# A change to a kernel

A Trainium2 kernel in raw Bass. Each change is traced through the code before it is run; then its result is given, and at the end why.

## The inputs

From the reference program:

~~~python
D_MODEL = 1024
BATCH = 1
SEQ = 128
DEPTH = 1
DEC_BATCH = 1
DEC_SEQ = 128
PAST_LEN = 128
GRID_W = 64
D_S5 = 768
S5_H = 16
N_S5_GROUPS = D_S5 // S5_H
S5_STATE = 64
D_FNET = D_MODEL - D_S5
N_FNET_GROUPS = 4
FNET_GW = D_FNET // N_FNET_GROUPS
N_EXPERTS = 32
TOP_K = 4
D_FF = D_MODEL
SWIGLU_LIMIT = 7.0
SWIGLU_ALPHA = 1.702
RMS_EPS = 1e-6
DT_MIN = 1e-3
DT_MAX = 1e-1
POS_TEMP = 10000.0
kernel_name = 'hymba_s5_fnet_moe_diffusion_step'
_drawn_inputs = setup_inputs
def setup_inputs(seed: int = 0) -> dict:
    key = jax.random.key(seed)
    ks = jax.random.split(key, 32)
    f32 = jnp.float32
    def nrm(k, shape, scale):
        return scale * jax.random.normal(k, shape, f32)
    G, P, H, E, D = N_S5_GROUPS, S5_STATE, S5_H, N_EXPERTS, D_MODEL
    lam_im = jnp.broadcast_to(jnp.pi * jnp.arange(P, dtype=f32), (DEPTH, 2, G, P)) + nrm(ks[7], (DEPTH, 2, G, P), 0.01)
    return {
        'x_prompt': nrm(ks[0], (BATCH, SEQ, D), 1.0),
        'x_sample': nrm(ks[1], (DEC_BATCH, DEC_SEQ, D), 1.0),
        'c': nrm(ks[2], (DEC_BATCH, D), 1.0),
        'state_s5_re': nrm(ks[3], (DEC_BATCH, DEPTH, 2, G, P), 0.3),
        'state_s5_im': nrm(ks[4], (DEC_BATCH, DEPTH, 2, G, P), 0.3),
        'c_ctx': nrm(ks[5], (D,), 1.0),
        'w_ada': nrm(ks[6], (DEPTH, D, 6 * D), D ** -0.5),
        'b_ada': nrm(ks[8], (DEPTH, 6 * D), 0.01),
        'norm1_g': 1.0 + nrm(ks[9], (DEPTH, D), 0.02),
        'w_in': nrm(ks[10], (DEPTH, D, D), D ** -0.5),
        's5_lam_re': -0.5 + nrm(ks[11], (DEPTH, 2, G, P), 0.01),
        's5_lam_im': lam_im,
        's5_log_dt': jax.random.uniform(ks[12], (DEPTH, 2, G), f32, math.log(DT_MIN), math.log(DT_MAX)),
        's5_b_re': nrm(ks[13], (DEPTH, 2, G, P, H), (2 * H) ** -0.5),
        's5_b_im': nrm(ks[14], (DEPTH, 2, G, P, H), (2 * H) ** -0.5),
        's5_c_re': nrm(ks[15], (DEPTH, 2, G, H, P), (2 * P) ** -0.5),
        's5_c_im': nrm(ks[16], (DEPTH, 2, G, H, P), (2 * P) ** -0.5),
        's5_d': nrm(ks[17], (DEPTH, D_S5), 1.0),
        's5_w_glu': nrm(ks[18], (DEPTH, D_S5, D_S5), D_S5 ** -0.5),
        'w_fnet': nrm(ks[19], (DEPTH, N_FNET_GROUPS, FNET_GW, FNET_GW), FNET_GW ** -0.5),
        'w_out': nrm(ks[20], (DEPTH, D, D), D ** -0.5),
        'norm2_g': 1.0 + nrm(ks[21], (DEPTH, D), 0.02),
        'w_router': nrm(ks[22], (DEPTH, D, E), D ** -0.5),
        'b_router': nrm(ks[23], (DEPTH, E), 0.01),
        'w_gate': nrm(ks[24], (DEPTH, E, D, D_FF), D ** -0.5),
        'b_gate': nrm(ks[25], (DEPTH, E, D_FF), 0.01),
        'w_up': nrm(ks[26], (DEPTH, E, D, D_FF), D ** -0.5),
        'b_up': nrm(ks[27], (DEPTH, E, D_FF), 0.01),
        'w_down': nrm(ks[28], (DEPTH, E, D_FF, D), D_FF ** -0.5),
        'b_down': nrm(ks[29], (DEPTH, E, D), 0.01),
        'norm_f_g': 1.0 + nrm(ks[30], (D,), 0.02),
    }
def setup_inputs(seed=0):
    import zlib
    import numpy as np
    out = dict(_drawn_inputs(seed))
    spreads = {}
    factors = {'s5_lam_re': 3.835,
     'b_router': 3.139,
     'b_gate': 8.0,
     'b_up': 8.0,
     'b_down': 8.0,
     'norm_f_g': 2.764}
    for name, (base, spread) in spreads.items():
        noise = np.random.default_rng([zlib.crc32(name.encode()), seed]).standard_normal(out[name].shape)
        drawn = base * np.exp(spread * noise) if base else spread * noise
        out[name] = __import__('jax').numpy.asarray(drawn.astype(out[name].dtype))
    for name, factor in factors.items():
        out[name] = (out[name] * factor).astype(out[name].dtype)
    return out
~~~

## The kernel

This version passes the check below. Parts that the changes do not touch are left out, as marked.

~~~python
import math
from contextlib import ExitStack
import numpy as np
import concourse.bass as bass
from concourse import mybir
F32 = mybir.dt.float32
BF16 = mybir.dt.bfloat16
I32 = mybir.dt.int32
ALU = mybir.AluOpType
ACT = mybir.ActivationFunctionType
AX = mybir.AxisListType
P = 128
D = 1024
L = 128
KD = D // P
CH = 4
NC = L // CH
G = 48
# ... lines 19 to 27 left out
NRT = NR + 1
HALF = 512
QU = D // 4
MODW = 256
# ... lines 32 to 60 left out
    tt = CH * (r % NC) + r // NC
# ... lines 62 to 76 left out
def position_table():
    t = np.arange(L)
    q = D // 4
# ... lines 80 to 84 left out
    return token_rows(np.zeros((L, D), np.float32), lat)
def token_rows(ctx, lat):
    a = np.stack([ctx, lat]).reshape(2, NC, 2, 2, D)
    return a.transpose(3, 0, 1, 2, 4).reshape(P, 2 * D)
# ... lines 89 to 92 left out
def laid_out(x):
# ... lines 94 to 102 left out
    rows = np.concatenate([x['b_ada'][0].reshape(6, 4, MODW), x['norm1_g'][0].reshape(1, 4, MODW),
# ... lines 104 to 107 left out
    w_ada = x['w_ada'][0].reshape(2, 4, P, 6, D).transpose(3, 0, 2, 1, 4).reshape(6, 2, P, 4 * D)
# ... lines 109 to 111 left out
    down = x['w_down'].reshape(1, NE, 4, P, 2, D).transpose(0, 1, 3, 2, 4, 5).reshape(1, NE, D, D)
    return [("constants", constant_tile(x['w_fnet'])), ("positions", position_table()),
            ("tokens", token_rows(x['x_prompt'][0], x['x_sample'][0])), ("params", params), ("b", bt), ("c", ct),
            ("rows", rows), ("skip", skip.reshape(2, HS, NP * HS)), ("w_ada", w_ada), ("w_in5", by_partition(x['w_in'][0][:, :DS5], KD)),
# ... lines 116 to 120 left out
def build(nc, cst_d, pos_d, x_d, params_d, b_d, c_d, rows_d, skip_d, w_ada, w_in5, w_inf, w_glu, w_out, biases, w_router,
          b_router, w_gate, w_up, w_down, norm_f_g, y_rows, new_re, new_im):
    ctx = ExitStack()
    with ctx:
        BASE = 128 + SCRATCH
        SLOT = 4 * D * 4
        RING = BASE
        A_OFF = RING + 3 * SLOT
# ... lines 129 to 133 left out
        X_OFF = RING + 11 * SLOT
        HT_OFF = X_OFF + 8192
        F_OFF = RING + NSLOT * SLOT
        def at(name, off, shape, dt=F32):
            n = int(np.prod(shape[1:])) * (2 if dt == BF16 else 4)
            assert off + n <= 229344, name
            return nc.alloc_sbuf_tensor_at(name, shape, dt, offset=off)
        ring = [at(f"ring{i}", RING + i * SLOT, [P, 4, D]) for i in range(NSLOT)]
        HOME = (((9, 10), (5, 6), (3, 4)), ((7, 8), (1, 2), (11, 0)))
        pairs = {a: at(f"pair{a}", RING + a * SLOT, [P, KD, D]) for a in (1, 3, 5, 7, 9)}
        spare = at("spare", D_OFF, [P, 4, D])
        spare_c = at("spare_c", C_OFF, [P, 4, D])
# ... lines 146 to 148 left out
        pos = at("pos", B_OFF + 12288, [P, 2, D])
        h_tok = at("h_tok", B_OFF + 12288, [P, 2, D])
# ... lines 151 to 154 left out
        braw = at("braw", B_OFF, [NE, 3, D])
        bias_mid = (at("bias_mid0", B_OFF + 19968, [NE, 2, D], BF16), at("bias_mid1", D_OFF, [NE, 1, D], BF16))
# ... lines 157 to 161 left out
        w5 = at("w5", RING, [P, KD, DS5])
        wfn = at("wfn", RING + KD * DS5 * 4, [P, KD, D - DS5])
        rb = at("rb", RING, [P, 3, D])
        h_mid = at("h_mid", RING + 12288, [P, D])
# ... lines 166 to 168 left out
        wout = at("wout", RING + SLOT, [P, NCT, D])
        wout_f = (at("wout_f0", F_OFF + 8192, [P, D]), at("wout_f1", HT_OFF, [P, D]))
        U = at("U", U_OFF, [P, NP, TC])
        scan_p = at("scan_p", U_OFF + 6144, [P, 2, 2 * G])
        x_tok = at("x_tok", X_OFF, [P, 2, D])
# ... lines 174 to 186 left out
        h2 = at("h2", F_OFF, [P, 2, D])
        Bt = at("Bt", F_OFF + 8192, [P, 2, G, HS])
        bias3 = at("bias3", F_OFF + 8192, [96, 3, D], BF16)
        CO = F_OFF + 8192 + 6144
        cst = at("cst", CO, [P, CW])
        CB = CO + _C["triu"][0] * 4
        otmp = at("otmp", CO + _C["ccbd"][0] * 4, [P, HALF])
        selT = at("selT", CB, [P, 2 * P])
        Xs = at("Xs", CB + 1024, [P, QU])
# ... lines 196 to 199 left out
        MD = CO + CW * 4
        mod = at("mod", MD, [P, 6 * MODW])
        gcl = at("gcl", MD, [P, QU])
        acts = at("acts", MD, [P, QU])
        sgm = at("sgm", MD + 1024, [P, QU])
        upc = at("upc", MD + 2048, [P, QU])
        actT = at("actT", MD + 3072, [P, 2, P])
        ys = at("ys", MD + 4096, [P, QU])
# ... lines 208 to 212 left out
        GA = MD + 6 * MODW * 4
# ... lines 214 to 224 left out
        cnt = at("cnt", GA + 1888, [NE, 8])
        cmp = at("cmp", GA + 1920, [NE, 68])
        tbl = at("tbl", GA + 2208, [1, 168], I32)
        brt_f = at("brt_f", GA + 3008, [1, 68])
        full_rounds = at("full_rounds", GA + 3296, [NE, 8])
        rsm = at("rsm", GA + 3328, [P, 2, 2])
        cs = at("cs", GA + 3584, [P, 46])
        ss = at("ss", GA + 3584 + 192, [P, 8])
        wrt = at("wrt", GA + 3584 + 224, [P, KD, NE])
        gate2 = (at("gate2_ctx", MD + 5 * 1024, [P, QU]), at("gate2_lat", GA + 3584 + 224, [P, QU]))
        g2x = at("g2x", GA, [P, QU])
        slot_w = at("slot_w", GA + 1024, [P, 2])
# ... lines 237 to 243 stand in the diff
        ps = ctx.enter_context(nc.psum_tensor("ps", [P, 8, HALF], F32))
        S = {}
        def sem(name):
            if name not in S:
                S[name] = ctx.enter_context(nc.semaphore(name))
            return S[name]
        N_T = 10
        NB = 5
        STAGES = (("hT", (1, 2)), ("m1T", (7,)), ("hTb", (3, 4)), ("gt0a", (2, 3)), ("m1Tb", (7,)), ("gt0b", (4, 6)), ("su", (5,)),
                  ("gt0c", (2, 3)), ("u0", (0, 1)), ("u1a", (4,)), ("gt1", (2, 3, 6, 2, 3, 6)), ("u1b", (5,)),
                  ("U", (0, 1, 2)), ("loc", (3, 4, 0, 1, 2, 3, 4, 0, 1, 2, 3, 4)), ("m12", (0,)), ("uf", (1,)), ("Z", (2, 3)), ("K", (4, 0, 1, 2)), ("yf", (3,)), ("rb0", (2, 3, 4, 6)), ("rb1", (2, 3, 4, 6)), ("y", (4, 6, 7)),
                  ("zT", (4, 6, 7)), ("glu", (4, 6, 7)), ("fin", (5,)), ("g2", (4,)), ("o", (0, 1, 2)), ("xT0", (5, 6)), ("lg0", (4,)), ("xT1", (5,)),
                  ("o3", (3,)), ("xT2", (6, 4)), ("lg1", (7,)), ("rk", (5,)), ("cu", (7,)), ("tb", (7,)))
        first, bank_of, turn_of, uses = {}, [], [], [0] * 8
        for n_, k_ in STAGES:
            first[n_] = len(bank_of)
            for i_ in range(k_ if isinstance(k_, int) else len(k_)):
                b_ = len(bank_of) % NB if isinstance(k_, int) else k_[i_]
                bank_of.append(b_)
                turn_of.append(uses[b_])
                uses[b_] += 1
        bank_full = sem("bank_full")
        bank_drained = [sem(f"bank_drained{b}") for b in range(8)]
        def bank(stage, i=0):
            return ps[:, bank_of[first[stage] + i], :]
        def claim(pe, stage, i=0):
            n = first[stage] + i
            if turn_of[n]:
                pe.wait_ge(bank_drained[bank_of[n]], turn_of[n])
            return bank(stage, i)
        def filled(eng, stage, i=0):
            eng.wait_ge(bank_full, first[stage] + i + 1)
            return bank(stage, i)
        def drained(ins, stage, i=0):
            ins.then_inc(bank_drained[bank_of[first[stage] + i]], 1)
# ... lines 279 to 287 stand in the diff
        EARLY = (((1, 0), 2), ((1, 1), SPARE), ((0, 0), SPARE_C), ((0, 1), 2), ((2, 0), 2), ((2, 1), 0), ((3, 0), 2), ((3, 1), 0),
                 ((4, 0), 2), ((4, 1), 1), ((5, 0), 0), ((5, 1), 2))
        early_home, early_turn, seen = {}, {}, [0] * 5
        for u_, h_ in EARLY:
            early_home[u_], early_turn[u_] = h_, seen[h_]
            seen[h_] += 1
        early_in = [sem(f"early_in{i}") for i in range(5)]
        early_used = [sem(f"early_used{i}") for i in range(5)]
        def early_tile(unit):
            h = early_home[unit]
            return spare if h == SPARE else spare_c if h == SPARE_C else ring[h]
        def early_wait(eng, unit):
            eng.wait_ge(early_in[early_home[unit]], 16 * (early_turn[unit] + 1))
            return early_tile(unit)
        def mod_bank(j):
            b, col = ((5, 0), (7, 0), (6, 0), (6, 1), (7, 0), (5, 0))[j]
            return ps[:, b, col * MODW:(col + 1) * MODW]
        block = ctx.enter_context(nc.Block())
        def store_tokens(eng, tau):
            eng.dma_start(y_rows[tau], yo[:, tau, :]).then_inc(sem("y_out"), 16)
# ... lines 308 to 330 left out
        def _(sp):
# ... lines 332 to 341 left out
            load(x_tok[:, :, :].rearrange("p t d -> p (t d)"), x_d, "x_in")
# ... lines 343 to 369 left out
            for k in range(2):
                load(wout_f[k][:, :], w_out[:, (NCT + k) * D:(NCT + k + 1) * D], "wout_f_in")
# ... lines 372 to 388 left out
            load(wout[:, :, :].rearrange("p k c -> p (k c)"), w_out[:, 0:NCT * D], "wout_in")
# ... lines 390 to 409 left out
            sp.wait_ge(sem("x2_seeded"), 4)
# ... lines 411 to 437 left out
            sp.wait_ge(unit_used[3], done)
            load_matrix(w_down[0, NE - 2], 0, 2)
            done = rounds_before(NE - 2)
            for m in range(2):
                sp.wait_ge(unit_used[m], done)
                load_matrix(W3[m][0, NE - 1], 1, m)
            sp.wait_ge(unit_used[2], done)
            load_half(w_down[0, NE - 1], 1, 0)
            sp.wait_ge(unit_used[0], rounds_before(NE - 1))
            load(gfs[:, :], norm_f_g, "gainf_in")
            sp.wait_ge(unit_used[3], done)
            for k in range(4):
# ... lines 450 to 456 stand in the diff
            kb, r, g2 = i // 4, i // 2 % 2, i % 2
            at0, rows = g2 * G + 16 * kb, slice(64 * d, 64 * d + 64)
            chunks = b[rows].rearrange("p (c x) -> p c x", x=16)
            return copy(SL[rows, 1:NC + 1, r, at0:at0 + 16], chunks[:, ::-1, :] if d else chunks)
        def uc_out(copy, b, tau, n, jj):
            return copy(uc[:, 24 * n:24 * n + 24, 2 * tau + jj, :],
                        b[64 * jj:64 * jj + 64, 0:384].rearrange("p (g h) -> p g h", h=HS))
        def zt_out(copy, b, kb):
            return copy(zT[:, 2 * kb:2 * kb + 2, :].rearrange("p g (j x) -> p j g x", j=CH),
                        b.rearrange("p (j g x) -> p j g x", j=CH, g=2))
        def one_stream(a, s):
            return a.rearrange("p (a s c) -> p a s c", s=2, c=NC)[:, :, s, :]
        def state_rows(copy, t, d):
            rows = slice(64 * d, 64 * d + 64)
            chunks = slice(NC - 1 - t, NC - 5 - t if t < NC - 4 else None, -1) if d else slice(t, t + 4)
            return copy(SC[rows, :, :, :, :].rearrange("p r g k (s c) -> p (r g k s) c", c=NC)[:, :, chunks],
                        SL[rows, t:t + 4, :, :].rearrange("p t r x -> p (r x) t"))
# ... lines 474 to 478 left out
        def _(pool):
# ... lines 480 to 486 left out
            for g2 in range(2):
                r0 = 64 * g2 + 32
                pool.tensor_tensor(KK[r0:r0 + 16, 0, :, :], KK[r0:r0 + 16, 0, :, :], skip[r0:r0 + 16, :, :], ALU.add)\
# ... lines 490 to 504 left out
            for tau in range(2):
                if tau:
                    pool.wait_ge(sem("h2_ready"), 2)
                    for b_ in range(2):
                        h = slice(b_ * HALF, (b_ + 1) * HALF)
                        pool.wait_ge(sem("x2_ready"), 3 + 2 * b_)
                        pool.tensor_tensor(h_mid[:, h], x_tok[:, tau, h], rb[:, 2, h], ALU.mult).then_inc(sem("hg_ready"), 1)
                else:
                    pool.wait_ge(sem("x2_ready"), 2)
                    pool.tensor_tensor(h_mid[:, :], x_tok[:, tau, :], rb[:, 2, :], ALU.mult).then_inc(sem("hg_ready"), 1)
                    for b_ in range(2):
                        pool.wait_ge(sem("hr_ready"), 2)
                        h = slice(b_ * HALF, (b_ + 1) * HALF)
                        pool.tensor_tensor(by_k(tau, b_), natural(h_mid[:, h]), natural(rb[:, 1, h]), ALU.add)\
                            .then_inc(sem("h2_ready"), 1)
            pool.memset(ys[:, :], 0.0).then_inc(sem("ys_ready"), 1)
            pool.wait_ge(sem("tables"), 1)
            pool.memset(selT[:, :], 0.0).then_inc(sem("selT_ready"), 2)
        @block.tensor
        def _(pe):
# ... lines 525 to 530 left out
            def mod_half(j, b_, ks=range(4)):
                out = mod_bank(j)
                w = early_wait(pe, (j, b_))
                for k in ks:
                    kk = 4 * b_ + k
                    for q in range(4):
                        ins = pe.matmul(out[32 * q:32 * q + 32, :], cs[:, 2 * kk:2 * kk + 32],
                                        w[:, k, q * MODW:(q + 1) * MODW], start=(kk == 0), stop=(kk == 7 and j == 1),
                                        skip_group_check=True)
# ... lines 540 to 548 left out
                for q in range(4):
                    ins = pe.matmul(out[32 * q:32 * q + 32, :], ident[:, 32 * q:32 * q + 32], mod[:, j * MODW:(j + 1) * MODW],
                                    start=False, stop=True, skip_group_check=True)
# ... lines 552 to 582 left out
            def project(n, tau, b, ready):
                for k in range(KD):
# ... lines 585 to 588 left out
                    ins = pe.matmul(b[:, 0:384], hT[:, k, tau * P:(tau + 1) * P], w5[:, k, n * 384:(n + 1) * 384],
                                    start=(k == 0), stop=(n == 1 and k == KD - 1), skip_group_check=True)
# ... lines 591 to 606 left out
            for kk in range(2):
                for q in range(4):
                    k = 2 * q + kk
                    ins = pe.matmul(b[32 * q:32 * q + 32, 0:384], shift_cols[:, 2 * k:2 * k + 32], w5[:, k, 0:384],
                                    start=(kk == 0), stop=(kk == 1), skip_group_check=True)
# ... lines 612 to 616 left out
            for tau in range(2):
                full(pe.matmul(u0[tau][:, 0:384], C("ssel"), shift_u[:, :], start=False, stop=True, skip_group_check=True))
# ... lines 619 to 636 left out
            for kb in range(3):
                for r in range(2):
                    banks = [claim(pe, "loc", 4 * kb + 2 * r + g2) for g2 in range(2)]
                    for n in range(8):
                        k = 8 * kb + n
                        for g2 in range(2):
                            rows = slice(64 * g2, 64 * g2 + 64)
                            o = banks[g2].rearrange("p (c n s) -> p n s c", n=8, s=2)
                            ins = pe.matmul(o[:, n], GT[rows, r, k, :], U[rows, k, :].rearrange("p (s c) -> p s c", c=NC),
# ... lines 646 to 693 left out
            def spread_row(j, stage, col):
                for q in range(4):
                    rows = slice(32 * q, 32 * q + 32)
                    ins = pe.matmul(bank(stage, q)[:, col:col + MODW], C("ssel", rows), mod[rows, j * MODW:(j + 1) * MODW],
                                    start=True, stop=True, skip_group_check=True)
# ... lines 699 to 706 left out
            def project_out(b, tau, dh, ks, last_k):
                for k in ks:
                    w = wout_f[k - NCT] if k >= NCT else wout[:, k, :]
                    ins = pe.matmul(b, ycT[:, k, tau * P:(tau + 1) * P], w[:, dh * HALF:(dh + 1) * HALF],
                                    start=(k == NCT), stop=(k == last_k), skip_group_check=True)
# ... lines 712 to 722 left out
            turn_rows(ps[:, 7, 0:256], 3)
            turn_rows(ps[:, 7, 256:512], 4).then_inc(sem("mT_full"), 1)
# ... lines 725 to 732 left out
            for k in range(KD):
                pe.matmul(ps[0:2, 5, 0:NE], modT2[:, 0, k, :], wrt[:, k, :], start=(k == 0), stop=False, skip_group_check=True)
            pe.matmul(ps[0:2, 5, 0:NE], C("ones", slice(0, 1))[:, 0:2], brt[:, :], start=False, stop=True,
                      skip_group_check=True).then_inc(sem("lgr_full"), 1)
# ... lines 737 to 739 left out
            for kb in range(3):
                b = claim(pe, "y", kb)
                for kk in range(8):
                    k = 8 * kb + kk
                    for g2 in range(2):
                        rows = slice(64 * g2, 64 * g2 + 64)
                        ins = pe.matmul(b[rows, kk * 64:(kk + 1) * 64], U[rows, k, :], T[rows, :, k, :],
                                        start=(kk == 0), stop=False, skip_group_check=True)
            pe.wait_ge(sem("lgr_ready"), 2)
            pe.matmul(ps[:, 5, 256:256 + NE + 2], C("ssel", slice(0, 2)), lgr[:, :], start=True, stop=True)\
                .then_inc(sem("lgc_full"), 1)
            pe.wait_ge(sem("states_laid"), NC // 2)
            for kb in range(3):
                b = bank("y", kb)
                for kk in range(8):
                    k = 8 * kb + kk
                    for r in range(2):
                        for g2 in range(2):
                            g = 2 * k + g2
                            ins = pe.matmul(b[64 * g2:64 * g2 + 64, kk * 64:(kk + 1) * 64],
                                            SC[:, r, g2, k, :], ca[:, r, 1:5, g, :],
                                            start=False, stop=(r == 1), skip_group_check=True)
# ... lines 762 to 786 left out
            for st in range(2):
                for q in range(4):
                    one_row = ident[:, 32 * q + st:32 * q + st + 1].broadcast_to([P, 32])
                    ins = pe.matmul(b[32 * q:32 * q + 32, st * QU:(st + 1) * QU], one_row, mod[:, 5 * MODW:6 * MODW],
                                    start=True, stop=True, skip_group_check=True)
            full(ins)
            pe.wait_ge(sem("wout_in"), 16)
            def turn_x2(b, tau, i):
                for n in range(4):
                    kt = 4 * i + n
                    ins = tr(b[:, n * P:(n + 1) * P], x_tok[:, tau, kt * P:(kt + 1) * P])
# ... lines 798 to 824 left out
            pe.matmul(rk[:, 0:NE], C("triu"), gt[:, 0, :], start=True, stop=True, skip_group_check=True)
            pe.matmul(rk[:, NE:2 * NE], C("ones"), gt[:, 0, :], start=False, stop=False, skip_group_check=True)
            pe.matmul(rk[0:NE, 64:65], gt[:, 0, :], C("ones")[:, 0:1], start=False, stop=False, skip_group_check=True)
            x2 = [claim(pe, "xT2", i) for i in range(2)]
            for i in range(2):
                pe.wait_ge(sem("x2_ready"), 4 + i)
                for n in range(2):
                    ins = tr(x2[i][:, n * P:(n + 1) * P], x_tok[:, 1, (4 + 2 * i + n) * P:(5 + 2 * i + n) * P])
# ... lines 833 to 837 left out
            def gather(r):
                pe.wait_ge(sem("sel_ready"), r + 1)
                for tau in range(2):
                    for dq in range(4):
                        ins = pe.matmul(pX[32 * dq:32 * dq + 32, :], sel[:, tau, :],
                                        h2[:, tau, dq * QU:(dq + 1) * QU], start=(tau == 0), stop=(tau == 1),
                                        skip_group_check=True)
# ... lines 845 to 851 left out
            pe.matmul(rk[0:NE, 64:65], gt[:, 1, :], C("ones")[:, 0:1], start=False, stop=True, skip_group_check=True)
            full(pe.matmul(rk[:, NE:2 * NE], C("triu"), gt[:, 1, :], start=False, stop=True, skip_group_check=True))
            pe.wait_ge(sem("h2_ready"), 4)
            gather(0)
            pe.wait_ge(sem("rounds_ready"), 1)
            b = claim(pe, "cu")
            full(pe.matmul(b[0:NE, 0:1], C("triu", slice(0, NE))[:, 0:NE], cnt[:, 1:2], start=True, stop=True))
            turn_x(0)
            pe.wait_ge(sem("cmp_ready"), 1)
            b = claim(pe, "tb")
            pe.matmul(b[0:1, 0:NRT], C("ones", slice(0, NE))[:, 0:1], cmp[:, 0:NRT], start=True, stop=True)
            pe.matmul(b[0:1, NRT:2 * NRT], cnt[:, 1:2], cmp[:, 0:NRT], start=True, stop=True)
            pe.matmul(b[0:1, 2 * NRT + NE:2 * NRT + NE + 1], cnt[:, 1:2], C("ones", slice(0, NE))[:, 0:1], start=True, stop=True)
            full(pe.matmul(b[0:1, 2 * NRT:2 * NRT + NE], cnt[:, 1:2], C("triu", slice(0, NE))[:, 0:NE],
                           start=True, stop=True))
# ... lines 867 to 877 stand in the diff
                pe.wait_ge(sem("selb_ready"), R + 1)
                for m, out in ((0, pG), (1, pU)):
                    if m == 1:
                        pe.wait_ge(sem("selT_ready"), 2 * R + 2)
                    for fq in range(4):
                        pe.matmul(out[32 * fq:32 * fq + 32, :], selb[:, :], bias3[:, m, fq * QU:(fq + 1) * QU],
                                  start=True, stop=False, skip_group_check=True)
                    for k in range(KD):
                        if k == 0:
                            pe.wait_ge(unit_in[turn][m], 16 * pair + 16)
                        for fq in range(4):
                            ins = pe.matmul(out[32 * fq:32 * fq + 32, :], XT[:, k % 2, (k // 2) * 32:(k // 2) * 32 + 32],
                                            tile_of(turn, m, k)[:, fq * QU:(fq + 1) * QU], start=False,
                                            stop=(k == KD - 1), skip_group_check=True)
# ... lines 892 to 898 left out
                for dq in range(4):
                    ins = pe.matmul(pY[32 * dq:32 * dq + 32, :], selb[:, :], bias3[:, 2, dq * QU:(dq + 1) * QU],
                                    start=True, stop=False, skip_group_check=True)
# ... lines 902 to 912 left out
                for k in range(KD):
# ... lines 914 to 917 left out
                    for dq in range(4):
                        ins = pe.matmul(pY[32 * dq:32 * dq + 32, :], actT[:, k % 2, (k // 2) * 32:(k // 2) * 32 + 32],
                                        tile_of(turn, 2, k)[:, dq * QU:(dq + 1) * QU], start=False, stop=(k == KD - 1),
                                        skip_group_check=True)
                    if k % 4 == 3:
                        ins.then_inc(unit_used[2 + k // 4], 1)
            for bb_ in range(8):
                pe.wait_ge(bank_drained[bb_], uses[bb_] - (bb_ == bank_of[first["tb"]]))
            def round_start(e):
                return pe.value_load(tbl[0:1, bass.ds(e + 2 * NRT, 1)], min_val=0, max_val=NR)
            pe.wait_ge(sem("x2_seeded"), 4)
# ... lines 929 to 944 left out
        def _(act):
            def copy_signal(dst, src, stage, i, s):
                drained(act.copy(dst, src), stage, i)
# ... lines 948 to 956 left out
            for tau in range(2):
                act.wait_ge(sem("pos_added"), tau + 1)
                act.activation(h_tok[:, tau, :], x_tok[:, tau, :], ACT.Square, scale=D ** -0.5, accum_out=ss[:, tau:tau + 1])\
                    .then_inc(sem("ss_ready"), 1)
            act.wait_ge(sem("ss_ready"), 2)
            act.activation(ss[:, 4:6], ss[:, 0:2], ACT.Sqrt, bias=EPS).then_inc(sem("rms_ready"), 1)
            act.wait_ge(sem("rs_ready"), 1)
            for tau in range(2):
                act.mul(h_tok[:, tau, :], x_tok[:, tau, :], ss[:, 6 + tau:7 + tau]).then_inc(sem("h_ready"), 1)
            act.wait_ge(sem("powers"), 1)
            act.copy(P4[0:64, :, :, :], Ap[0:64, :, 3::-1, :]).then_inc(sem("P4_ready"), 1)
            act.copy(P4[64:128, :, :, :], Ap[64:128, :, 0:4, :]).then_inc(sem("P4_ready"), 1)
            def turned(stage, cols):
                b = filled(act, stage)[:, 0:256].rearrange("p (k q r) -> p k q r", k=2, q=4)
                drained(act.copy(cols.rearrange("p (q k s) -> p k q s", k=2, s=2), b[:, :, :, 0:2]), stage)
                emptied(act, stage)
            turned("m1T", scale_cols[:, :])
            for k in range(KD):
                b = filled(act, "hT" if k < 4 else "hTb", k // 2 % 2)[:, (k % 2) * 256:(k % 2 + 1) * 256]
                for s in range(2):
                    act.mul(one_stream(hT[:, k, :], s), one_stream(b, s), scale_cols[:, 2 * k + s:2 * k + s + 1]).then_inc(sem("hT_scaled"), 1)
                if k % 2 == 1:
                    act.wait_ge(sem("hT_scaled"), 2 * k + 2)
                    act.sem_inc(bank_drained[bank_of[first["hT" if k < 4 else "hTb"] + k // 2 % 2]], 1)
            act.copy(Aj[0:64, :, :, :], Ap[0:64, :, 1:5, :]).then_inc(sem("tables_laid"), 1)
            act.copy(Aj[64:128, :, :, :], Ap[64:128, :, 4:0:-1, :]).then_inc(sem("tables_laid"), 1)
# ... lines 983 to 986 left out
            act.copy(a4(0, 0), per_stream(Ap[:, 0, 4, :])).then_inc(sem("tables_laid"), 1)
            act.copy(a4(0, 1), per_stream(Ap[:, 0, 4, :])).then_inc(sem("tables_laid"), 1)
            act.copy(a4(1, 0), per_stream(Ap[:, 1, 4, :])).then_inc(sem("tables_laid"), 1)
            act.mul(a4(1, 1), per_stream(Ap[:, 1, 4, :]), -1.0).then_inc(sem("tables_laid"), 1)
            def gt_out(r, stage, i, at):
                b = filled(act, stage, i)
                drained(act.copy(GT[:, r, 4 * at:4 * at + 4, :], b.rearrange("p (k x) -> p k x", x=P)), stage, i)
# ... lines 994 to 998 left out
            fwd, bwd = slice(0, 64), slice(64, 128)
            for x in (0, 2):
                act.copy(bb[fwd, 0, :, x, :], gm[fwd, 0, :, 3, :]).then_inc(sem("bb_laid"), 1)
            for x in (1, 2):
                act.copy(bb[bwd, 0, :, x, :], gm[bwd, 0, :, 0, :]).then_inc(sem("bb_laid"), 1)
# ... lines 1004 to 1008 left out
            act.copy(mod[:, 0:MODW], mod_bank(0)).then_inc(sem("shift_row"), 1)
# ... lines 1010 to 1025 left out
            def uc_halves(n, tau, stage, i):
                b = filled(act, stage, i)
                uc_out(act.copy, b, tau, n, 0).then_inc(sem("uc_ready"), 1)
                drained(uc_out(act.copy, b, tau, n, 1), stage, i)
# ... lines 1030 to 1037 left out
            act.copy(bb[fwd, 1, :, 0, :], gm[fwd, 1, :, 3, :]).then_inc(sem("bb_laid"), 1)
            act.copy(bb[bwd, 1, :, 1, :], gm[bwd, 1, :, 0, :]).then_inc(sem("bb_laid"), 1)
            act.mul(bb[fwd, 1, :, 2, :], gm[fwd, 1, :, 3, :], -1.0).then_inc(sem("bb_laid"), 1)
            act.mul(bb[bwd, 1, :, 2, :], gm[bwd, 1, :, 0, :], -1.0).then_inc(sem("bb_laid"), 1)
# ... lines 1042 to 1047 left out
            for i in range(12):
                loc_out(act.copy, filled(act, "loc", i), i, 0).then_inc(sem("loc_ready_act"), 1)
# ... lines 1050 to 1054 left out
            def lay_states(t, halves=(0, 1)):
                act.wait_ge(sem("state"), t + 3)
                for d in halves:
                    state_rows(act.copy, t, d).then_inc(sem("states_laid"), 1)
# ... lines 1059 to 1061 left out
            for t in range(2):
                ins = act.copy(ufT[:, t, :, :].rearrange("p s (j c) -> p s j c", c=NC),
# ... lines 1064 to 1082 left out
            def spread(stage, j, col):
                src = [filled(act, stage, q) for q in range(4)][3]
                for b0, b1, q in ((2, 4, 0), (4, 5, 2), (6, 7, 3)):
                    act.copy(rb[:, j, q * MODW:(q + b1 - b0) * MODW].rearrange("p (b c) -> p b c", c=MODW),
                             ps[:, b0:b1, col:col + MODW]).then_inc(sem("rb_parts"), 1)
# ... lines 1088 to 1091 left out
            for q in range(4):
                act.sem_inc(bank_drained[bank_of[first["rb0"] + q]], 1)
# ... lines 1094 to 1097 left out
            for q in range(4):
                act.sem_inc(bank_drained[bank_of[first["rb1"] + q]], 1)
            act.sem_inc(sem("rb_ready"), 3)
            act.wait_ge(sem("mT_full"), 1)
            mT = ps[:, 7, :].rearrange("p (j k q r) -> p j k q r", j=2, k=2, q=4)
            for j in range(2):
                act.copy(modT2[:, j, :, :].rearrange("p (q k) s -> p k q s", k=2), mT[:, j, :, :, 0:2])\
# ... lines 1105 to 1109 left out
            act.copy(lgr[:, NE:NE + 2], C("eye", slice(0, 2))[:, 0:2]).then_inc(sem("lgr_ready"), 1)
            act.wait_ge(sem("lgr_full"), 1)
            act.copy(lgr[:, 0:NE], ps[0:2, 5, 0:NE]).then_inc(sem("lgr_ready"), 1)
            lay_states(24)
            act.wait_ge(sem("lgc_full"), 1)
            act.copy(lgc[:, :], ps[:, 5, 256:256 + NE + 2]).then_inc(sem("lgc_ready"), 1)
# ... lines 1116 to 1122 left out
            for kb in range(3):
                b = filled(act, "zT", kb)
                drained(zt_out(act.copy, b, kb), "zT", kb)
# ... lines 1126 to 1135 left out
            act.copy(gate2[0][:, :], b[:, 0:QU]).then_inc(sem("gate2_ready"), 1)
            drained(act.copy(gate2[1][:, :], b[:, QU:2 * QU]), "g2")
# ... lines 1138 to 1140 left out
            act.activation(ss[:, 2:3], ss[:, 4:5], ACT.Sqrt)
# ... lines 1142 to 1148 left out
            act.activation(h2[:, 0, :], x_tok[:, 0, :], ACT.Square, scale=D ** -0.5, accum_out=ss[:, 0:1]).then_inc(sem("ss_ready"), 1)
            act.wait_ge(sem("ss_ready"), 3)
            act.activation(ss[:, 4:5], ss[:, 0:1], ACT.Sqrt, bias=EPS).then_inc(sem("rms_ready"), 1)
            act.wait_ge(sem("rs_ready"), 2)
            act.wait_ge(sem("hg_ready"), 1)
            for b_ in range(2):
                h = slice(b_ * HALF, (b_ + 1) * HALF)
                act.mul(h_mid[:, h], h_mid[:, h], ss[:, 6:7]).then_inc(sem("hr_ready"), 1)
# ... lines 1157 to 1161 left out
            act.activation(h2[:, 1, 0:HALF], x_tok[:, 1, 0:HALF], ACT.Square, scale=D ** -0.5, accum_out=ss[:, 3:4])\
                .then_inc(sem("half_squared"), 1)
            act.wait_ge(sem("half_squared"), 1)
            act.activation(ss[:, 3:4], ss[:, 3:4], ACT.Identity, bias=EPS).then_inc(sem("half_squared"), 1)
            act.wait_ge(sem("x2_ready"), 5)
            act.activation(h2[:, 1, HALF:D], x_tok[:, 1, HALF:D], ACT.Square, scale=D ** -0.5, accum_out=ss[:, 1:2])\
                .then_inc(sem("ss_ready"), 1)
            act.wait_ge(sem("half_squared"), 2)
            act.wait_ge(sem("ss_ready"), 4)
            act.activation(ss[:, 5:6], ss[:, 1:2], ACT.Sqrt, bias=ss[:, 3:4]).then_inc(sem("rms_ready"), 1)
            act.wait_ge(sem("rs_ready"), 3)
            for b_ in range(2):
# ... lines 1174 to 1183 stand in the diff
                act.wait_ge(sem("gathered"), r + 1)
                act.copy(Xs[:, :], pX).then_inc(sem("Xs_ready"), 1)
            empty_x(0)
            act.wait_ge(sem("X_turned"), 1)
            act.copy(XT[:, :, :], pT.rearrange("p (n x) -> p n x", x=P)).then_inc(sem("XT_ready"), 1)
            act.wait_ge(sem("tables"), 1)
            total = act.value_load(tbl[0:1, 2 * NRT + NE:2 * NRT + NE + 1], min_val=NE, max_val=NR)
            with act.Fori(0, total) as R:
                act.wait_ge(sem("gcl_ready"), R + 1)
                act.activation(sgm[:, :], gcl[:, :], ACT.Sigmoid, scale=1.702).then_inc(sem("sgm_ready"), 1)
                empty_x(R + 1)
                act.wait_ge(sem("sel_turned"), R + 1)
                for st in range(2):
                    act.activation(one_stream(selT[:, :], st), one_stream(pS, st), ACT.Identity,
                                   accum_out=slot_w[:, st:st + 1]).then_inc(sem("selT_ready"), 1)
# ... lines 1199 to 1212 stand in the diff
        @block.vector
        def _(dve):
            n_ = [0]
            def link(ins):
                n_[0] += 1
                ins.then_inc(sem("dve_chain"), 1)
                dve.wait_ge(sem("dve_chain"), n_[0])
            def tt(o, a, b_, op):
                link(dve.tensor_tensor(o, a, b_, op))
            v = lambda i: sc[:, i, :]
            dve.wait_ge(sem("params_in"), 16)
            lr, li = PT[:, 0:48], PT[:, 48:96]
# ... lines 1225 to 1229 left out
            link(dve.tensor_scalar(v(5), v(2), 1.0 / TWO_PI, ROUND_MAGIC, ALU.mult, ALU.add))
            link(dve.tensor_scalar(v(5), v(5), -ROUND_MAGIC, None, ALU.add))
            link(dve.scalar_tensor_tensor(out=v(6), in0=v(5), scalar=-C1, in1=v(2), op0=ALU.mult, op1=ALU.add))
            link(dve.scalar_tensor_tensor(out=v(6), in0=v(5), scalar=-C2, in1=v(6), op0=ALU.mult, op1=ALU.add))
            link(dve.scalar_tensor_tensor(out=v(6), in0=v(5), scalar=-C3, in1=v(6), op0=ALU.mult, op1=ALU.add))
# ... lines 1235 to 1237 left out
            link(dve.tensor_scalar(v(7), v(7), -1.0, math.pi / 2, ALU.mult, ALU.add))
# ... lines 1239 to 1246 left out
            tt(v(10), v(10), v(11), ALU.add)
# ... lines 1248 to 1255 left out
            def cmul(ore, oim, ar, ai, br, bi, t):
# ... lines 1257 to 1261 left out
                tt(oim, oim, t, ALU.add)
            dve.wait_ge(sem("x_in"), 16)
            dve.wait_ge(sem("pos_in"), 16)
            for tau in range(2):
                tt(x_tok[:, tau, :], x_tok[:, tau, :], pos[:, tau, :], ALU.add)
# ... lines 1267 to 1270 left out
            link(dve.reciprocal(ss[:, 6:8], ss[:, 4:6]))
            dve.sem_inc(sem("rs_ready"), 1)
            cmul(A(0, 4), A(1, 4), A(0, 2), A(1, 2), A(0, 2), A(1, 2), v(5))
            dve.sem_inc(sem("powers"), 1)
            link(dve.tensor_scalar(v(12), A(0, 1), -1.0, None, ALU.add))
            tt(v(13), v(12), v(0), ALU.mult)
            tt(v(5), A(1, 1), li, ALU.mult)
            tt(v(13), v(13), v(5), ALU.add)
# ... lines 1279 to 1286 left out
            tt(scale_row, mod_bank(1), scale_row, ALU.add)
            link(dve.scalar_tensor_tensor(out=scale_row, in0=scale_row, scalar=1.0, in1=gains[:, 0, :], op0=ALU.add, op1=ALU.mult))
# ... lines 1289 to 1301 left out
            tt(gm[:, 1], gm[:, 1], prod[:, :, :, :], ALU.add)
# ... lines 1303 to 1324 left out
            for i in range(12):
                link(loc_out(dve.tensor_copy, filled(dve, "loc", i), i, 1))
                dve.wait_ge(sem("loc_ready_act"), i + 1)
                dve.sem_inc(bank_drained[bank_of[first["loc"] + i]], 1)
            def both(step):
                return SL[:, step, :, :]
            for step in range(NC):
                link(dve.tensor_tensor(scan_w[:, :, :, :], a4c[:, :, :, :],
                                       both(step).unsqueeze(1).broadcast_to([P, 2, 2, 2 * G]), ALU.mult))
                link(dve.tensor_tensor(scan_p[:, :, :], scan_w[:, 0, :, :], scan_w[:, 1, ::-1, :], ALU.add))
                dve.tensor_tensor(both(step + 1), both(step + 1), scan_p[:, :, :], ALU.add).then_inc(sem("state"), 1)
# ... lines 1336 to 1342 left out
            for n, mid in ((slice(0, 2), bias_mid[0]), (slice(2, 3), bias_mid[1])):
# ... lines 1344 to 1354 left out
            def residual(tau, dh, stage, i=0):
                h = slice(dh * HALF, (dh + 1) * HALF)
                b = filled(dve, stage, i)
                tt(otmp[:, :], b, rb[:, 0, h], ALU.mult)
                dve.sem_inc(bank_drained[bank_of[first[stage] + i]], 1)
                for h in ((h,) if tau == 0 or dh == 0 else (slice(HALF, HALF + 256), slice(HALF + 256, D))):
                    tt(x_tok[:, tau, h], x_tok[:, tau, h], otmp[:, h.start - dh * HALF:h.stop - dh * HALF], ALU.add)
                    dve.sem_inc(sem("x2_ready"), 1)
            def scales(tau):
                dve.wait_ge(sem("rms_ready"), 2 + tau)
                link(dve.reciprocal(ss[:, 6 + tau:7 + tau], ss[:, 4 + tau:5 + tau]))
                dve.sem_inc(sem("rs_ready"), 1)
                tt(rsm[:, tau, :], lgc[:, NE:NE + 2], ss[:, 6 + tau:7 + tau].broadcast_to([P, 2]), ALU.mult)
            def logits(tau):
                b = filled(dve, f"lg{tau}")
                link(dve.scalar_tensor_tensor(out=lg[:, tau, :], in0=b[:, 0:NE], scalar=rsm[:, tau, 0:1], in1=lgc[:, 0:NE],
                                              op0=ALU.mult, op1=ALU.add))
                link(dve.scalar_tensor_tensor(out=lg[:, tau, :], in0=b[:, NE:2 * NE], scalar=rsm[:, tau, 1:2],
                                              in1=lg[:, tau, :], op0=ALU.mult, op1=ALU.add))
                dve.sem_inc(bank_drained[bank_of[first[f"lg{tau}"]]], 1)
# ... lines 1375 to 1390 left out
            for i in range(2):
                b = filled(dve, "xT2", i)
                link(dve.tensor_copy(hT[:, 4 + 2 * i:6 + 2 * i, P:2 * P], b[:, 0:2 * P].rearrange("p (k x) -> p k x", x=P)))
                dve.sem_inc(bank_drained[bank_of[first["xT2"] + i]], 1)
# ... lines 1395 to 1399 left out
            for b_ in range(2):
                h = slice(b_ * HALF, (b_ + 1) * HALF)
                dve.wait_ge(sem("hr_ready"), 3 + b_)
                tt(by_k(1, b_), natural(h_mid[:, h]), natural(rb[:, 1, h]), ALU.add)
# ... lines 1404 to 1410 left out
            link(dve.scalar_tensor_tensor(out=r1c[:, 0:2], in0=b[:, 0:2 * NE:NE], scalar=1.0, in1=gt[:, :, 0],
                                          op0=ALU.add, op1=ALU.mult))
# ... lines 1413 to 1416 left out
            link(dve.tensor_scalar(full_rounds[:, :], C("iota", slice(0, NE))[:, 0:8], float(SL_), cnt[:, 0:1],
                                   ALU.mult, ALU.is_lt))
            link(dve.tensor_reduce(cnt[:, 1:2], full_rounds[:, :], AX.X, ALU.add))
            dve.sem_inc(sem("rounds_ready"), 1)
            link(dve.scalar_tensor_tensor(out=rank[:, :, :], in0=b[:, 0:2 * NE].rearrange("p (t e) -> p t e", e=NE),
                                          scalar=1.0, in1=gt[:, :, :], op0=ALU.add, op1=ALU.mult))
            dve.sem_inc(bank_drained[bank_of[first["rk"]]], 1)
            link(dve.tensor_scalar(rank[:, :, :], rank[:, :, :], -1.0, None, ALU.add))
            b = filled(dve, "cu")
            tt(cnt[:, 4:5], b[0:NE, 0:1], cnt[:, 1:2], ALU.add)
            dve.sem_inc(bank_drained[bank_of[first["cu"]]], 1)
            link(dve.tensor_scalar(cmp[:, 0:NRT], C("iota", slice(0, NE))[:, 0:NRT], cnt[:, 4:5], None, ALU.is_ge))
# ... lines 1429 to 1431 left out
            link(dve.tensor_reduce(r1c[:, 4:6], ex[:, :, :], AX.X, ALU.add))
# ... lines 1433 to 1437 left out
            tt(brt_f[:, 0:NRT], C("iota", slice(0, 1))[:, 0:NRT], b[0:1, NRT:2 * NRT], ALU.subtract)
            link(dve.tensor_scalar(tbl[:, NRT:2 * NRT], brt_f[:, 0:NRT], float(SL_), None, ALU.mult))
            dve.sem_inc(bank_drained[bank_of[first["tb"]]], 1)
# ... lines 1441 to 1462 left out
            with dve.Fori(0, total) as R:
# ... lines 1464 to 1472 left out
                dve.scalar_tensor_tensor(out=upc[:, :], in0=upc[:, :], scalar=1.0, in1=gcl[:, :], op0=ALU.add,
# ... lines 1474 to 1480 left out
                dve.tensor_copy(actT[:, :, :], pA.rearrange("p (n x) -> p n x", x=P)).then_inc(sem("actT_ready"), 1)
                dve.wait_ge(sem("X_turned"), R + 2)
                dve.tensor_copy(XT[:, :, :], pT.rearrange("p (n x) -> p n x", x=P)).then_inc(sem("XT_ready"), 1)
                dve.wait_ge(sem("selT_ready"), 2 * R + 4)
                dve.tensor_scalar(slot_s[:, :], slot_w[:, :], 0.0, None, ALU.is_gt).then_inc(sem("slot_s_ready"), 1)
                dve.wait_ge(sem("slot_s_ready"), R + 1)
                dve.tensor_scalar(g2x[:, :], gate2[0][:, :], slot_s[:, 0:1], None, ALU.mult).then_inc(sem("g2x_ready"), 1)
                dve.wait_ge(sem("g2x_ready"), 2 * R + 1)
                dve.scalar_tensor_tensor(out=g2x[:, :], in0=gate2[1][:, :], scalar=slot_s[:, 1:2], in1=g2x[:, :],
                                         op0=ALU.mult, op1=ALU.add).then_inc(sem("g2x_ready"), 1)
                dve.wait_ge(sem("g2x_ready"), 2 * R + 2)
                dve.wait_ge(unit_used[3], R + 1)
# ... lines 1493 to 1521 stand in the diff
    from concourse.bass_utils import run_bass_kernel_spmd
    nc = bacc.Bacc("TRN2", target_bir_lowering=False, num_devices=1, dynamic_dma_scratch_size=SCRATCH)
    arrays, args = {}, []
    for name, a in laid_out({k: np.asarray(v) for k, v in inputs.items()}):
        a = np.ascontiguousarray(a)
        arrays[f"in_{name}"] = a
        args.append(nc.dram_tensor(f"in_{name}", a.shape, mybir.dt.from_np(a.dtype), kind="ExternalInput").ap())
    for i, shape in enumerate(_OUTS):
        args.append(nc.dram_tensor(f"out_{i}", shape, F32, kind="ExternalOutput").ap())
    build(nc, *args)
    r = run_bass_kernel_spmd(nc, [arrays], core_ids=[0])
    out = [r.results[0][f"out_{i}"] for i in range(len(_OUTS))]
    tokens = np.asarray(out[0]).reshape(2, 2, 2, NC, D).transpose(2, 3, 0, 1, 4).reshape(2, 1, L, D)
    return tokens[0], tokens[1], out[1], out[2]
~~~

## The check

Each version is built for the chip and then run in the instruction-level simulator with its race detector on. The run must end, and the outputs must be finite and agree with the reference within bounds. A version can fail by a data race, a semaphore race, a deadlock, NaN or inf, wrong values, a read of memory that it has not written, or a refusal by the build. The simulator fills memory that was never written with NaN and refuses most reads of bytes that still belong to an earlier tile.

## Change 1, to the kernel above

~~~diff
--- before.py
+++ after.py
@@ -237,7 +237,7 @@
         slot_s = at("slot_s", GA + 1056, [P, 2])
         gfs = at("gfs", RING + HOME[0][0][0] * SLOT, [P, D])
         yo = at("yo", RING + SLOT, [P, 2, D])
-        sq_end = at("sq_end", RING + SLOT + 8192, [P, 4, HALF])
+        sq_end = at("sq_end", RING + SLOT + 8192, [P, 2, D])
         def C(name, rows=slice(None)):
             a, b = _C[name]
             return cst[rows, a:b]
@@ -279,9 +279,9 @@
         def emptied(eng, stage, i=0):
             n = first[stage] + i
             eng.wait_ge(bank_drained[bank_of[n]], turn_of[n] + 1)
-        OUT = [[ps[:, dq, tau * QU:(tau + 1) * QU] for dq in range(4)] for tau in range(2)]
-        def out_half(h):
-            return ps[:, 2 * h:2 * h + 2, :].rearrange("p q (t c) -> p q t c", t=2)
+        OUT = [[ps[:, 2 * tau + dq // 2, dq % 2 * QU:(dq % 2 + 1) * QU] for dq in range(4)] for tau in range(2)]
+        def out_tile(tau):
+            return ps[:, 2 * tau:2 * tau + 2, :].rearrange("p b c -> p (b c)")
         pG, pU, pX, pY = (ps[:, b, 0:QU] for b in (4, 5, 6, 7))
         pA, pS, pT = (ps[:, b, QU:2 * QU] for b in (4, 5, 6))
         SPARE, SPARE_C = 3, 4
@@ -450,7 +450,7 @@
                 sp.dma_start(ring[HOME[1][2][1]][:, k, :],
                              w_down[0, NE - 1].rearrange("(p b k) c -> b p k c", p=P, b=2)[1][:, k, :])\
                     .then_inc(last_in[k], 16)
-            sp.wait_ge(sem("y_ready"), 1)
+            sp.wait_ge(sem("y_first"), 1)
             store_tokens(sp, 0)
             sp.wait_ge(sem("y_out"), 16 * 2)
         def loc_out(copy, b, i, d):
@@ -867,11 +867,13 @@
             def scatter(r):
                 pe.wait_ge(sem("ys_ready"), r + 2)
                 pe.wait_ge(sem("selT_ready"), 2 * r + 4)
-                for tau in range(2):
-                    for dq in range(4):
-                        rows = slice(32 * dq, 32 * dq + 32)
-                        ins = pe.matmul(OUT[tau][dq], selT[rows, tau * P:(tau + 1) * P], ys[rows, :],
-                                        start=False, stop=False, skip_group_check=True)
+                for n, (tau, dq) in enumerate(((0, 0), (0, 2), (1, 1), (1, 3), (0, 1), (0, 3), (1, 0), (1, 2))):
+                    if n == 4:
+                        ins.then_inc(sem("scatter_half"), 1)
+                        pe.wait_ge(sem("scatter_half"), r + 2)
+                    rows = slice(32 * dq, 32 * dq + 32)
+                    ins = pe.matmul(OUT[tau][dq], selT[rows, tau * P:(tau + 1) * P], ys[rows, :],
+                                    start=False, stop=False, skip_group_check=True)
                 ins.then_inc(sem("scattered"), 1)
             def expert_round(R, pair, turn, last=False, bound=None):
                 pe.wait_ge(sem("XT_ready"), R + 1)
@@ -1174,10 +1176,9 @@
                 h = slice(b_ * HALF, (b_ + 1) * HALF)
                 act.wait_ge(sem("hg_ready"), 2 + b_)
                 act.mul(h_mid[:, h], h_mid[:, h], ss[:, 7:8]).then_inc(sem("hr_ready"), 1)
-            for dq in range(4):
-                act.wait_ge(bank_drained[dq], uses[dq])
-                act.copy(ps[:, dq, :].rearrange("p (t c) -> p t c", t=2), x_tok[:, :, dq * QU:(dq + 1) * QU])\
-                    .then_inc(sem("x2_seeded"), 1)
+            for n in range(4):
+                act.wait_ge(bank_drained[n], uses[n])
+                act.copy(ps[:, n, :], x_tok[:, n // 2, n % 2 * HALF:(n % 2 + 1) * HALF]).then_inc(sem("x2_seeded"), 1)
             act.wait_ge(sem("lmax_ready"), 1)
             act.activation(ex[:, :, :], eq[0][:, :, :], ACT.Exp).then_inc(sem("ex_ready"), 1)
             def empty_x(r):
@@ -1199,14 +1200,16 @@
             act.activation(ss[:, 2:3], ss[:, 6:7], ACT.Sqrt)
             act.wait_ge(sem("scattered"), total + 1)
             for tau in range(2):
-                for h in range(2):
-                    if h or tau:
-                        act.wait_ge(sem("xg_ready"), 2 * tau + h)
-                    act.activation(sq_end[:, 2 * tau + h, :].rearrange("p (q c) -> p q c", q=2), out_half(h)[:, :, tau, :], ACT.Square,
-                                   scale=D ** -0.5, accum_out=rsm[:, tau, h:h + 1]).then_inc(sem("ss_ready"), 1)
-                act.wait_ge(sem("ms_ready"), tau + 1)
+                if tau == 1:
+                    act.wait_ge(sem("xg_ready"), 1)
+                act.activation(sq_end[:, tau, :], out_tile(tau), ACT.Square, scale=D ** -0.5, accum_out=ss[:, tau:tau + 1])\
+                    .then_inc(sem("ss_ready"), 1)
+                act.wait_ge(sem("ss_ready"), 5 + tau)
                 act.activation(ss[:, 4 + tau:5 + tau], ss[:, tau:tau + 1], ACT.Sqrt, bias=EPS).then_inc(sem("rms_ready"), 1)
-            act.wait_ge(sem("y_ready"), 2)
+            act.wait_ge(sem("rs_ready"), 5)
+            act.wait_ge(sem("xg_ready"), 1)
+            act.mul(yo[:, 1, HALF:D], yo[:, 1, HALF:D], ss[:, 7:8]).then_inc(sem("y_ready"), 1)
+            act.wait_ge(sem("y_ready"), 3)
             store_tokens(act, 1)
             act.wait_ge(sem("y_out"), 16 * 2)
             act.wait_ge(sem("state_out"), 64)
@@ -1493,29 +1496,20 @@
                 dve.tensor_tensor(ys[:, :], pY, g2x[:, :], ALU.mult).then_inc(sem("ys_ready"), 1)
             dve.wait_ge(sem("scattered"), total + 1)
             dve.wait_ge(sem("gainf_in"), 16)
-            def with_gain(tau, h):
-                cols = slice(h * HALF, (h + 1) * HALF)
-                dve.tensor_tensor(yo[:, tau, cols].rearrange("p (q c) -> p q c", q=2), out_half(h)[:, :, tau, :],
-                                  gfs[:, cols].rearrange("p (q c) -> p q c", q=2), ALU.mult).then_inc(sem("xg_ready"), 1)
-            def mean_square(tau):
-                dve.wait_ge(sem("ss_ready"), 6 + 2 * tau)
-                tt(ss[:, tau:tau + 1], rsm[:, tau, 0:1], rsm[:, tau, 1:2], ALU.add)
-                dve.sem_inc(sem("ms_ready"), 1)
-            def finish(tau):
+            def with_gain(tau):
+                dve.tensor_tensor(yo[:, tau, :], out_tile(tau), gfs[:, :], ALU.mult).then_inc(sem("xg_ready"), 1)
+            def root(tau):
                 dve.wait_ge(sem("rms_ready"), 4 + tau)
                 link(dve.reciprocal(ss[:, 6 + tau:7 + tau], ss[:, 4 + tau:5 + tau]))
-                dve.wait_ge(sem("xg_ready"), 2 * tau + 2)
-                link(dve.tensor_scalar(yo[:, tau, :], yo[:, tau, :], ss[:, 6 + tau:7 + tau], None, ALU.mult))
-                dve.sem_inc(sem("y_ready"), 1)
-            with_gain(0, 1)
+                dve.sem_inc(sem("rs_ready"), 1)
+            with_gain(1)
             dve.wait_ge(sem("ss_ready"), 5)
-            with_gain(0, 0)
-            mean_square(0)
-            with_gain(1, 1)
-            finish(0)
-            mean_square(1)
-            with_gain(1, 0)
-            finish(1)
+            with_gain(0)
+            root(0)
+            dve.wait_ge(sem("xg_ready"), 2)
+            dve.tensor_scalar(yo[:, 0, :], yo[:, 0, :], ss[:, 6:7], None, ALU.mult).then_inc(sem("y_first"), 1)
+            root(1)
+            dve.tensor_scalar(yo[:, 1, 0:HALF], yo[:, 1, 0:HALF], ss[:, 7:8], None, ALU.mult).then_inc(sem("y_ready"), 2)
 _OUTS = [(2, P, D), (1, 1, 2, G, ST), (1, 1, 2, G, ST)]
 def kernel(**inputs):
     import concourse.bacc as bacc
~~~

### Trace

1. The hunks, in order.
 - `sq_end` becomes `[P, 2, D]` at the same offset.
 - `OUT[tau][dq]` moves from bank dq, columns tau*256, to bank 2*tau + dq//2, columns (dq%2)*256. `out_tile(tau)` replaces `out_half(h)`.
 - SP's wait moves from `y_ready` 1 to `y_first` 1.
 - `scatter` is reordered, with a new semaphore `scatter_half`.
 - ACT seeds banks 0-3 in the new layout.
 - ACT's tail takes one square per tau into `ss[:, tau]`, then scales half of `yo[:, 1]`.
 - DVE's tail is `with_gain(1)`, `with_gain(0)`, `root`, and two scalings. `ms_ready` and the late use of `rsm` go.

2. `sq_end` bytes. Old: 4*512*4 = 8192. New: 2*1024*4 = 8192, at RING+SLOT+8192. `yo` takes 8192 from RING+SLOT, so the two abut without overlap. Row tau of the new view covers the same 4096 bytes as rows 2*tau and 2*tau+1 of the old one. No allocation grows.

3. Does the new layout agree between its users? Scatter for tau=0: dq 0 → bank 0 columns 0-255, dq 1 → bank 0 columns 256-511, dq 2 → bank 1 low, dq 3 → bank 1 high. For tau=1 the same in banks 2 and 3. Flattening banks 2*tau and 2*tau+1 gives column dq*256 + c. The seed for n=3 copies `x_tok[:, 1, 512:1024]` into bank 3, and n=1 copies `x_tok[:, 0, 512:1024]` into bank 1. `gfs[:, :]` is in natural order. All three agree.

4. Can the seeds start too early? Each waits `bank_drained[n]` at `uses[n]`, the same banks as before, now in full-width rows. They read final `x_tok`: ACT has already passed `x2_ready` 5, and residual gives 2 for tau 0, 1 for tau 1 dh 0, and 2 for tau 1 dh 1, making 5. The four increments still make `x2_seeded` 4, which SP and PE await.

5. Are the has_written bits set where scatter adds with `start=False`? The Trainium skill, "PSUM — Partial Sum Buffer", says that ACT writes leave the bits alone and that a matmul adds only where the bit is set. Stages "o" (banks 0,1,2) and "o3" (bank 3) are the last stages on banks 0-3. `project_out` writes 512-wide to all 128 partitions, with `start=(k == NCT)` and the full width following. So every column of each bank has its bit. Old and new layouts each use all 512 columns of those four banks, hence the remapping meets no clear bit.

6. Two row tiles in one bank. Previously row tile dq always used bank dq. Now bank 0 takes tiles 0 and 1, bank 1 takes 2 and 3, and likewise for banks 2 and 3. The PSUM page warns that different row tiles writing one bank together collide. First four: (0,0) bank 0, (0,2) bank 1, (1,1) bank 2, (1,3) bank 3, all distinct. At n=4 the increment sits on the fourth matmul, and `pe.wait_ge(sem("scatter_half"), r + 2)` holds the rest. MATMULs complete in program order, per "TensorE: Matmul & The Clock Gate", so the fourth's completion covers the first three. Last four: (0,1) bank 0, (0,3) bank 1, (1,0) bank 2, (1,2) bank 3, again distinct.

7. Do the counts of `scatter_half` fit? `ys_ready` is 1 from the pool memset and `selT_ready` 2, so the first call is r=-1: waits 1, 2, and half 1, after one increment. r=0 expects 2 after two increments. The last, r=total-1, expects total+1, matching the `scattered` total awaited by ACT and DVE. One increment per call keeps this exact. The Python name `ins` at n=4 is the n=3 matmul, and the final `scattered` increment lands on n=7.

8. What separates one scatter's second half from the next one's first, say (0,1) in bank 0 followed by (0,0)? The next must meet `ys_ready` r+2. The DVE write of `ys` follows `dve.wait_ge(unit_used[3], R + 1)`, whose increment is on the round's last `pY` matmul. The call sites of `scatter` are left out. However, `ys` is a single buffer, and its reuse in the passing version requires the previous scatter to precede that `pY` matmul; completion in program order then finishes it. No printed line contradicts this.

9. ACT's tail with numbers. `ss_ready` stands at 4 beforehand (printed waits 2, 3, 4). After `scattered`, the square of tau 0 reads banks 0,1 and makes 5; the wait 5+0 meets it. Sqrt raises `rms_ready` from 3 to 4. For tau 1, `xg_ready` 1 is needed first, then banks 2,3 are read, `ss_ready` 6, wait 6, and `rms_ready` 5. Summing squares scaled by D^-0.5 over 1024 columns gives the mean square directly, so dropping the two-part addition is sound. Each accumulator read by Sqrt is behind a semaphore wait.

10. DVE beside it. `with_gain(1)` reads banks 2,3 while ACT reads 0,1. It then waits `ss_ready` 5 before `with_gain(0)` reads 0,1, while ACT's second square on 2,3 needs `xg_ready` 1, and that is `with_gain(1)` complete, since DVE is the only incrementer and in order. Could both engines ever share a bank? Only pairs (0,1) against (2,3) overlap in time. Nor do the two waits form a cycle: `with_gain(1)` and the first square each need only `scattered`, besides the loaded gain.

11. The roots. `root(0)` waits `rms_ready` 4, links the reciprocal into `ss[:, 6:7]`, and takes `rs_ready` from 3 to 4. The earlier dummy Sqrt reading `ss[:, 6:7]` precedes ACT's real one in queue order, so the overwrite is ordered. DVE waits `xg_ready` 2, scales `yo[:, 0]`, and `y_first` releases SP. `root(1)` waits 5 and makes `rs_ready` 5. `ss[:, 4:6]` were last read by reciprocals that ACT saw through `rs_ready` 2 and 3.

12. Splitting the last scaling. DVE takes `yo[:, 1, 0:HALF]`, after its own `xg_ready` 2. ACT takes `yo[:, 1, HALF:D]` after `rs_ready` 5 and `xg_ready` 1, which is the write of `yo[:, 1]` because that one is issued first. Columns are disjoint. `y_ready` gets 2 and 1; the wait for 3 requires both, in either order, so no subset can pass it. The store therefore sees all of tau 1.

13. Leftovers. `ms_ready` loses its increments and waits together. SP no longer reads `y_ready`, where a value of 1 would have come from ACT. Both stores still add 16 to `y_out`, and both queues await 32. Operands: fp32 PSUM inputs spanning two adjacent banks, one PSUM tensor per DVE op, the other in SBUF starting on partition 0. These are legal. Two semaphores come and one goes.

14. Weighing: nothing found fails. The riskiest new access is two row tiles in one bank in `scatter`, closed within a call by `pe.wait_ge(sem("scatter_half"), r + 2)`. Across calls it rests on the `ys_ready` chain, partly through left-out call sites. The forecast is a pass.

Verdict before the run: it passes the check (chance of passing: 88 in 100).

### Result

The version passed the check. It also gave the right result on a Trainium2 chip.

## Why change 1 passed

A near version failed with a data race:

~~~text
PsumBankConflict: PSUM bank conflict (core 0): PE WRITE(ps) and the earlier PE WRITE(ps) both use PSUM bank 0, partitions 0-31, and nothing orders them: the earlier instruction is PE instruction #963 and engine PE is only synchronized with PE instructions through #882. PSUM collision: two Tensor Engine matmuls from different row tiles (stationary operands at SBUF partitions 0 and 32, tiling mode 32x128) write the same PSUM bank quadrant (partitions 0-127 and 0-127) without ordering. The PE array runs different row tiles of one tiling mode concurrently; on trn2 this is NRT error 1004 (PSUM_COLLISION) at 4 or more fp32 columns per matmul and silently wrong sums at 1-2 columns.
[cut]
~~~

From that version to this one:

~~~diff
--- before.py
+++ after.py
@@ -868,5 +868,8 @@
                 pe.wait_ge(sem("ys_ready"), r + 2)
                 pe.wait_ge(sem("selT_ready"), 2 * r + 4)
-                for tau, dq in ((0, 0), (0, 2), (1, 1), (1, 3), (0, 1), (0, 3), (1, 0), (1, 2)):
+                for n, (tau, dq) in enumerate(((0, 0), (0, 2), (1, 1), (1, 3), (0, 1), (0, 3), (1, 0), (1, 2))):
+                    if n == 4:
+                        ins.then_inc(sem("scatter_half"), 1)
+                        pe.wait_ge(sem("scatter_half"), r + 2)
                     rows = slice(32 * dq, 32 * dq + 32)
                     ins = pe.matmul(OUT[tau][dq], selT[rows, tau * P:(tau + 1) * P], ys[rows, :],
~~~

The change puts row tiles 0 and 1 in banks 0 and 2, and row tiles 2 and 3 in banks 1 and 3, because `OUT[tau][dq]` now uses bank `2 * tau + dq // 2`. Before, row tile `dq` wrote only to bank `dq`.

In `scatter`, the first four writes go to banks 0, 1, 2, 3, and so do the last four, with the other row tile of each pair. Each group is free of conflict, but bank 0 is written by (0, 0) and then by (0, 1). `ins.then_inc(sem("scatter_half"), 1)` sits on the fourth matmul, and `pe.wait_ge(sem("scatter_half"), r + 2)` holds the fifth. The tensor engine page says that MATMULs complete in program order, so this one increment covers all four.

The near version has the same order of pairs without those lines. Its message reports stationary operands at partitions 0 and 32 writing bank 0, with PE synchronized only through #882 when #963 is the earlier write. The two matmuls are likely (0, 0) and (0, 1) of one scatter. The rule is in the message and in the PSUM page: different row tiles of one tiling mode may not write one PSUM bank quadrant at the same time, and software must order them.

The trace in hindsight. The forecast was right. Step 6 decided it: it recounts to banks 0, 1, 2, 3 in each half, and names the wait that the near version lacks. Step 8 rested on left-out call sites for the order between one scatter's second half and the next one's first; step 7 took the r = -1 first call from counts, not from a printed call. The passing run settles both doubts for the checker, and the correct result on the chip supports them. The counts in steps 9 to 12 hold: `ss_ready` reaches 6, `rms_ready` 5, `rs_ready` 5 and `y_ready` 3.

To carry over. When a change remaps PSUM outputs so that matmuls of one tiling mode with stationary operands at different 32-partition starts share a bank quadrant, list bank, quadrant and row tile in issue order and look for a completion wait or an explicit drain between any two different row tiles on one bank quadrant, across successive calls too.
